# A change to a kernel

A Trainium2 kernel in Tile for eight cores. Each change is traced through the code before it is run; then its result is given, and at the end why.

## The inputs

From the reference program:

~~~python
D_MODEL = 2048
BATCH = 1
SEQ = 256
DEPTH = 1
CHUNK = 64
N_META = 16
ATT_HEADS = 16
ATT_HEAD_DIM = 128
ATT_WIDTH = ATT_HEADS * ATT_HEAD_DIM
CONV_WIDTH = D_MODEL
CONV_GROUPS = 16
CONV_K = 3
Q_BLOCK = 128
EPS = 1e-6
_IN_SIZES = (ATT_WIDTH, ATT_WIDTH, ATT_WIDTH, ATT_HEADS, ATT_WIDTH,
             CONV_WIDTH, CONV_WIDTH, CONV_WIDTH, CONV_WIDTH, D_MODEL, D_MODEL)
N_IN = 4 * ATT_WIDTH + ATT_HEADS + 4 * CONV_WIDTH + 2 * D_MODEL
kernel_name = "fox_shortconv_gated_hybrid_block"
_drawn_inputs = setup_float32
def setup_float32(seed: int = 0) -> dict:
    key = jax.random.key(0)
    ks = jax.random.split(key, 11)
    f32 = jnp.float32
    x = jax.random.normal(ks[0], (BATCH, SEQ, D_MODEL), f32)
    meta_tokens = jax.random.normal(ks[1], (N_META, D_MODEL), f32)
    norm_gain = 1.0 + 0.01 * jax.random.normal(ks[2], (DEPTH, D_MODEL), f32)
    w_in = jax.random.normal(ks[3], (DEPTH, D_MODEL, N_IN), f32) * D_MODEL ** -0.5
    b_f = (jnp.linspace(1.0, 6.0, ATT_HEADS, dtype=f32)[None, :]
           + 0.1 * jax.random.normal(ks[4], (DEPTH, ATT_HEADS), f32))
    conv_w = jax.random.normal(ks[5], (DEPTH, CONV_K, CONV_WIDTH), f32) * CONV_K ** -0.5
    w_att_o = jax.random.normal(ks[6], (DEPTH, ATT_WIDTH, D_MODEL), f32) * ATT_WIDTH ** -0.5
    w_conv_o = jax.random.normal(ks[7], (DEPTH, CONV_WIDTH, D_MODEL), f32) * CONV_WIDTH ** -0.5
    w_out = jax.random.normal(ks[8], (DEPTH, D_MODEL, D_MODEL), f32) * D_MODEL ** -0.5
    final_gain = 1.0 + 0.01 * jax.random.normal(ks[9], (D_MODEL,), f32)
    return {"x": x, "meta_tokens": meta_tokens, "norm_gain": norm_gain, "w_in": w_in,
            "b_f": b_f, "conv_w": conv_w, "w_att_o": w_att_o, "w_conv_o": w_conv_o,
            "w_out": w_out, "final_gain": final_gain}
def setup_float32(seed=0):
    import zlib
    import numpy as np
    out = dict(_drawn_inputs(seed))
    spreads = {}
    factors = {}
    for name, (base, spread) in spreads.items():
        noise = np.random.default_rng([zlib.crc32(name.encode()), seed]).standard_normal(out[name].shape)
        drawn = base * np.exp(spread * noise) if base else spread * noise
        out[name] = __import__('jax').numpy.asarray(drawn.astype(out[name].dtype))
    for name, factor in factors.items():
        out[name] = (out[name] * factor).astype(out[name].dtype)
    return out
def setup_inputs():
    return {k: jnp.asarray(v).astype(jnp.bfloat16) for k, v in setup_float32(0).items()}
~~~

## The kernel

This version passes the check below.

~~~python
import concourse.bass as bass
from concourse import mybir
from concourse.masks import make_causal_mask, make_identity, make_upper_triangular
AF = mybir.ActivationFunctionType
ALU = mybir.AluOpType
BF = mybir.dt.bfloat16
F32 = mybir.dt.float32
AX = mybir.AxisListType
D = 2048
KB = 16
NM = 16
L = 256
T = NM + L
EPS = 1e-6
OFF = dict(q=0, k=2048, v=4096, f=6144, z=6160, u=8208, gb=10256, gc=12304, zc=14352, ma=16400, mc=18448)
def input_shard_spec():
    r8 = ("core_a", "core_b", "hbm")
    return {
        "b_f": (None, r8),
        "conv_w": (None, None, r8),
        "w_att_o": (None, None, r8),
        "w_conv_o": (None, None, r8),
        "w_out": (None, None, r8),
        "final_gain": (r8,),
    }
def kernel(tc, ins, outs):
    nc = tc.nc
    ALL = [list(range(8))]
    out = outs[0]
    pid = nc.sync.partition_id()
    with (
        tc.sbuf_pool(name="const", bufs=1) as cp,
        tc.sbuf_pool(name="wts", bufs=1) as wp,
        tc.sbuf_pool(name="act", bufs=1) as ap_,
        tc.sbuf_pool(name="tmp", bufs=2) as tp,
        tc.psum_pool(name="psp", bufs=4) as psp,
        tc.psum_pool(name="psa", bufs=2) as psa,
        tc.psum_pool(name="pst", bufs=2) as pst,
    ):
        x = ins["x"]
        xr = ap_.tile([128, 2, D], BF, name="xr")
        mr = ap_.tile([NM, D], BF, name="mr")
        gc_rows = cp.tile([22, 128], BF, name="gc_rows")
        nc.scalar.dma_start(out=gc_rows[0:16, :], in_=ins["norm_gain"][0].rearrange("(a b) -> a b", b=128))
        nc.scalar.dma_start(out=gc_rows[16:22, :], in_=ins["conv_w"][0].rearrange("j (a b) -> (j a) b", b=128))
        for c in range(4):
            s = bass.ts(c, 512)
            nc.scalar.dma_start(out=xr[:, :, s], in_=x[0, :, s].rearrange("(t p) d -> p t d", p=128))
            if c == 0:
                nc.scalar.dma_start(out=mr[:], in_=ins["meta_tokens"][:, :])
        bfb = cp.tile([128, 2], BF, name="bfb")
        fgb = cp.tile([128, 256], BF, name="fgb")
        nc.gpsimd.dma_start(out=bfb[:], in_=ins["b_f"][0:1, :].to_broadcast([128, 2]))
        nc.gpsimd.dma_start(out=fgb[:], in_=ins["final_gain"][:].unsqueeze(0).to_broadcast([128, 256]))
        W = {}
        win = ins["w_in"][0].rearrange("(k p) n -> p k n", p=128)
        def load_w(key, n=256):
            ts_ = []
            for h in range(2):
                t = wp.tile([128, 8, n], BF, name=f"w_{key}{h}")
                step = 256 if n == 256 else 2
                nc.sync.dma_start(out=t[:], in_=win[:, 8 * h : 8 * h + 8, bass.ds(pid * step + OFF[key], n)])
                ts_.append(t)
            W[key] = ts_
        def load_o(key, src):
            ts_ = []
            v = src[0].rearrange("(k p) n -> p k n", p=128)
            for h in range(2):
                t = wp.tile([128, 8, 256], BF, name=f"w_{key}{h}")
                nc.sync.dma_start(out=t[:], in_=v[:, 8 * h : 8 * h + 8, :])
                ts_.append(t)
            W[key] = ts_
        load_w("v")
        with nc.allow_non_contiguous_dma(reason="two forget columns"):
            load_w("f", 2)
        for key in ("q", "k", "z", "u", "gc", "gb", "zc", "ma", "mc"):
            load_w(key)
        load_o("ao", ins["w_att_o"])
        load_o("co", ins["w_conv_o"])
        load_o("wo", ins["w_out"])
        xres = ap_.tile([128, 2, 256], BF, name="xres")
        nc.sync.dma_start(out=xres[:], in_=x[0, :, bass.ds(pid * 256, 256)].rearrange("(t p) d -> p t d", p=128))
        def wk(key, kb):
            return W[key][kb // 8][:, kb % 8, :]
        ident = cp.tile([128, 128], BF, name="ident")
        make_identity(nc, ident[:])
        maskneg = cp.tile([128, 128], BF, name="maskneg")
        make_causal_mask(nc, maskneg[:], mask_val=-1e30)
        tri = cp.tile([128, 256], BF, name="tri")
        nc.vector.memset(tri[:, 128:256], 1.0)
        make_upper_triangular(nc, tri[:, 0:128], val=1.0, diag=True)
        trim = cp.tile([NM, T], BF, name="trim")
        nc.vector.memset(trim[:, NM:T], 1.0)
        make_upper_triangular(nc, trim[:, 0:NM], val=1.0, diag=True)
        onesf = cp.tile([128, 128], F32, name="onesf")
        nc.vector.memset(onesf[:], 1.0)
        identf = cp.tile([128, 128], F32, name="identf")
        nc.vector.tensor_copy(out=identf[:], in_=ident[:])
        mhalf = cp.tile([128, 1], F32, name="mhalf")
        nc.vector.memset(mhalf[:], -0.5)
        gps = pst.tile([128, 22], BF, name="tr")
        nc.tensor.transpose(gps[:], gc_rows[:], ident[0:22, 0:22])
        gcv = cp.tile([128, 22], F32, name="gcv")
        nc.vector.tensor_copy(out=gcv[:], in_=gps[:])
        hT = ap_.tile([128, KB, T], BF, name="hT")
        for kb in range(KB):
            ps = psp.tile([128, T], BF, name="proj")
            c = bass.ts(kb, 128)
            nc.tensor.transpose(ps[:, NM : NM + 128], xr[:, 0, c], ident[:])
            nc.tensor.transpose(ps[:, NM + 128 : T], xr[:, 1, c], ident[:])
            nc.tensor.transpose(ps[:, 0:NM], mr[:, c], ident[0:NM, 0:NM])
            if kb % 3 == 2:
                nc.scalar.activation(hT[:, kb, :], ps[:], AF.Copy, scale=gcv[:, kb : kb + 1])
            else:
                nc.vector.tensor_scalar(out=hT[:, kb, :], in0=ps[:], scalar1=gcv[:, kb : kb + 1], scalar2=None, op0=ALU.mult)
        rows = [(mr[:], NM), (xr[:, 0, :], 128), (xr[:, 1, :], 128)]
        TOK = [(0, NM), (NM, 128), (NM + 128, 128)]
        rs = []
        junk_t = cp.tile([128, D], BF, name="sqj")
        bps = psa.tile([128, T], F32, name="att")
        for i, (src, n) in enumerate(rows):
            junk = junk_t[0:n, :]
            ss = cp.tile([n, 1], F32, name=f"ss{i}")
            nc.scalar.activation(junk, src, AF.Square, accum_out=ss[:])
            ms = cp.tile([n, 1], F32, name=f"ms{i}")
            nc.vector.tensor_scalar(out=ms[:], in0=ss[:], scalar1=1.0 / D, scalar2=EPS, op0=ALU.mult, op1=ALU.add)
            r = cp.tile([n, 1], F32, name=f"rs{i}")
            nc.gpsimd.tensor_tensor(out=r[:], in0=ms[:], in1=mhalf[0:n, :], op=ALU.pow)
            rs.append(r)
            dg = cp.tile([n, n], F32, name=f"dg{i}")
            nc.vector.tensor_scalar(out=dg[:], in0=identf[0:n, 0:n], scalar1=r[:], scalar2=None, op0=ALU.mult)
            o_, n_ = TOK[i]
            nc.tensor.matmul(bps[:, o_ : o_ + n_], lhsT=onesf[0:n, :], rhs=dg[:], start=True, stop=True)
        rsb = cp.tile([128, T], F32, name="rsb")
        nc.vector.tensor_copy(out=rsb[:], in_=bps[:])
        rsb2 = cp.tile([128, T], F32, name="rsb2")
        nc.vector.tensor_tensor(out=rsb2[:], in0=rsb[:], in1=rsb[:], op=ALU.mult)
        vs = []
        nlf = []
        for i, (o_, n) in enumerate(TOK):
            ps = psp.tile([n, 258], F32, name="proj")
            for kb in range(KB):
                nc.tensor.matmul(ps[:, 0:256], lhsT=hT[:, kb, o_ : o_ + n], rhs=wk("v", kb), start=(kb == 0), stop=False, skip_group_check=True)
                nc.tensor.matmul(ps[:, 256:258], lhsT=hT[:, kb, o_ : o_ + n], rhs=wk("f", kb), start=False, stop=(kb == KB - 1), skip_group_check=True)
            v = ap_.tile([n, 256], BF, name=f"v{i}")
            nc.scalar.activation(v[:], ps[:, 0:256], AF.Copy, scale=rs[i][:])
            vs.append(v)
            fl = cp.tile([n, 2], F32, name=f"fl{i}")
            nc.vector.scalar_tensor_tensor(out=fl[:], in0=ps[:, 256:258], scalar=rs[i][:], in1=bfb[0:n, :], op0=ALU.mult, op1=ALU.add)
            ab = cp.tile([n, 2], F32, name=f"ab{i}")
            nc.scalar.activation(ab[:], fl[:], AF.Abs)
            ex = cp.tile([n, 2], F32, name=f"ex{i}")
            nc.scalar.activation(ex[:], ab[:], AF.Exp, scale=-1.0)
            lnv = cp.tile([n, 2], F32, name=f"lnv{i}")
            nc.scalar.activation(lnv[:], ex[:], AF.Ln, bias=1.0)
            mx = cp.tile([n, 2], F32, name=f"mx{i}")
            nc.vector.tensor_scalar(out=mx[:], in0=fl[:], scalar1=-1.0, scalar2=0.0, op0=ALU.mult, op1=ALU.max)
            nl = cp.tile([n, 2], F32, name=f"nl{i}")
            nc.vector.tensor_tensor(out=nl[:], in0=mx[:], in1=lnv[:], op=ALU.add)
            hi = cp.tile([n, 2], BF, name=f"hi{i}")
            nc.vector.tensor_copy(out=hi[:], in_=nl[:])
            lo = cp.tile([n, 2], BF, name=f"lo{i}")
            nc.vector.tensor_tensor(out=lo[:], in0=nl[:], in1=hi[:], op=ALU.subtract)
            hib = cp.tile([n, 2, 128], BF, name=f"hib{i}")
            nc.vector.tensor_copy(out=hib[:], in_=hi[:].unsqueeze(2).to_broadcast([n, 2, 128]))
            lob = cp.tile([n, 2, 128], BF, name=f"lob{i}")
            nc.vector.tensor_copy(out=lob[:], in_=lo[:].unsqueeze(2).to_broadcast([n, 2, 128]))
            nlf.append((hib, lob))
        def proj(key, j, lo, n):
            ps = psp.tile([128, n], F32, name="proj")
            for kb in range(KB):
                nc.tensor.matmul(ps[:], lhsT=wk(key, kb)[:, bass.ts(j, 128)], rhs=hT[:, kb, lo : lo + n], start=(kb == 0), stop=(kb == KB - 1))
            return ps
        qT = ap_.tile([128, 2, L], BF, name="qT")
        kT = ap_.tile([128, 2, T], BF, name="kT")
        for j in range(2):
            ps = proj("q", j, NM, L)
            nc.vector.scalar_tensor_tensor(out=qT[:, j, :], in0=ps[:], scalar=128.0 ** -0.5, in1=rsb[:, NM:T], op0=ALU.mult, op1=ALU.mult)
        for j in range(2):
            ps = proj("k", j, 0, T)
            nc.vector.tensor_tensor(out=kT[:, j, :], in0=ps[:], in1=rsb[:], op=ALU.mult)
        probs = {}
        for h in range(2):
            for qt in range(2):
                kn = NM + 128 * (qt + 1)
                s = psa.tile([128, T], F32, name="att")
                nc.tensor.matmul(s[:, 0:kn], lhsT=qT[:, h, bass.ts(qt, 128)], rhs=kT[:, h, 0:kn], start=True, stop=False, skip_group_check=True)
                for part in range(2):
                    nc.tensor.matmul(s[:, 0:kn], lhsT=nlf[0][part][:, h, :], rhs=trim[:, 0:kn], start=False, stop=False, skip_group_check=True)
                    nc.tensor.matmul(s[:, NM:kn], lhsT=nlf[1][part][:, h, :], rhs=tri[:, 0 : kn - NM], start=False, stop=False, skip_group_check=True)
                    if qt == 1:
                        nc.tensor.matmul(s[:, NM + 128 : kn], lhsT=nlf[2][part][:, h, :], rhs=tri[:, 0:128], start=False, stop=False, skip_group_check=True)
                nc.tensor.matmul(s[:, kn - 128 : kn], lhsT=ident[:], rhs=maskneg[:], start=False, stop=True, skip_group_check=True)
                nm = tp.tile([128, 1], F32, name="nm")
                nc.vector.tensor_reduce(out=nm[:], in_=s[:, 0:kn], op=ALU.max, axis=AX.X, negate=True)
                p = tp.tile([128, T], BF, name="p")
                sm = tp.tile([128, 1], F32, name="sm")
                nc.scalar.activation(p[:, 0:kn], s[:, 0:kn], AF.Exp, bias=nm[:], accum_out=sm[:])
                ri = tp.tile([128, 1], F32, name="ri")
                nc.vector.reciprocal(out=ri[:], in_=sm[:])
                pn = ap_.tile([128, T], BF, name=f"pn{h}{qt}")
                nc.vector.tensor_scalar(out=pn[:, 0:kn], in0=p[:, 0:kn], scalar1=ri[:], scalar2=None, op0=ALU.mult)
                probs[h, qt] = pn
        oT = ap_.tile([128, 2, L], BF, name="oT")
        for h in range(2):
            for qt in range(2):
                pn = probs[h, qt]
                nk = qt + 2
                tps = pst.tile([128, 3, 128], BF, name="tr")
                for i in range(nk):
                    o_, n = TOK[i]
                    nc.tensor.transpose(tps[0:n, i, :], pn[:, o_ : o_ + n], ident[:])
                pT = tp.tile([128, 3, 128], BF, name="pT")
                nc.vector.tensor_copy(out=pT[0:NM, 0, :], in_=tps[0:NM, 0, :])
                nc.vector.tensor_copy(out=pT[:, 1:nk, :], in_=tps[:, 1:nk, :])
                ops = psa.tile([128, 128], F32, name="att")
                for i in range(nk):
                    o_, n = TOK[i]
                    nc.tensor.matmul(ops[:], lhsT=vs[i][:, bass.ts(h, 128)], rhs=pT[0:n, i, :], start=(i == 0), stop=(i == nk - 1))
                nc.scalar.activation(oT[:, h, bass.ts(qt, 128)], ops[:], AF.Copy)
        a_mine = ap_.tile([128, 2, L], BF, name="a_mine")
        c_mine = ap_.tile([128, 2, L], BF, name="c_mine")
        a_all = ap_.tile([128, 8, 2, L], BF, name="a_all")
        c_all = ap_.tile([128, 8, 2, L], BF, name="c_all")
        m_mine = [ap_.tile([128, 2, 128], BF, name=f"m_mine{t}") for t in range(2)]
        m_all = [ap_.tile([128, 8, 2, 128], BF, name=f"m_all{t}") for t in range(2)]
        o_mine = [ap_.tile([128, 258], BF, name=f"o_mine{t}") for t in range(2)]
        o_all = [ap_.tile([128, 8, 258], BF, name=f"o_all{t}") for t in range(2)]
        with tc.collective(
            replica_groups=ALL,
            shared_outs=[a_all[:], c_all[:]] + [t[:] for t in m_all] + [t[:] for t in o_all],
            sems=6,
        ) as cc:
            def gather(slot, every, mine, pat):
                inc = cc.remote_dma_broadcast_einops(every, mine, remote_sem=cc.sems[slot], repeat=pat)
                cc.wait_inc(cc.sems[slot], inc, acquire=[every])
            def silu_gate(ps, o_):
                zs = tp.tile([128, L], F32, name="zs", tag="f32t", bufs=10)
                nc.vector.tensor_tensor(out=zs[:], in0=ps[:], in1=rsb[:, NM:T], op=ALU.mult)
                sg = tp.tile([128, L], F32, name="sg", tag="f32t", bufs=10)
                nc.scalar.activation(sg[:], zs[:], AF.Sigmoid)
                gz = tp.tile([128, L], F32, name="gz", tag="f32t", bufs=10)
                nc.vector.tensor_tensor(out=gz[:], in0=zs[:], in1=sg[:], op=ALU.mult)
                nc.vector.tensor_tensor(out=o_[0], in0=o_[1], in1=gz[:], op=ALU.mult)
            for j in range(2):
                ps = proj("z", j, NM, L)
                silu_gate(ps, (a_mine[:, j, :], oT[:, j, :]))
            gather(0, a_all[:], a_mine[:], "R p j t -> S p R j t")
            for j in range(2):
                pu = proj("u", j, NM - 2, L + 2)
                pg = proj("gc", j, NM - 2, L + 2)
                t1 = tp.tile([128, L + 2], F32, name="t1", tag="f32t", bufs=10)
                nc.vector.tensor_tensor(out=t1[:], in0=pu[:], in1=rsb2[:, NM - 2 : T], op=ALU.mult)
                cu = tp.tile([128, L + 2], F32, name="cu", tag="f32t", bufs=10)
                nc.vector.tensor_tensor(out=cu[:], in0=pg[:], in1=t1[:], op=ALU.mult)
                cw = [gcv[:, 16 + 2 * i + j : 17 + 2 * i + j] for i in range(3)]
                acc = tp.tile([128, L], F32, name="acc", tag="f32t", bufs=10)
                nc.vector.tensor_scalar(out=acc[:], in0=cu[:, 0:L], scalar1=cw[0], scalar2=None, op0=ALU.mult)
                acc2 = tp.tile([128, L], F32, name="acc2", tag="f32t", bufs=10)
                nc.vector.scalar_tensor_tensor(out=acc2[:], in0=cu[:, 1 : L + 1], scalar=cw[1], in1=acc[:], op0=ALU.mult, op1=ALU.add)
                acc3 = tp.tile([128, L], F32, name="acc3", tag="f32t", bufs=10)
                nc.vector.scalar_tensor_tensor(out=acc3[:], in0=cu[:, 2 : L + 2], scalar=cw[2], in1=acc2[:], op0=ALU.mult, op1=ALU.add)
                acc4 = tp.tile([128, L], F32, name="acc4", tag="f32t", bufs=10)
                nc.vector.tensor_tensor(out=acc4[:], in0=acc3[:], in1=rsb[:, NM:T], op=ALU.mult)
                pb = proj("gb", j, NM, L)
                acc5 = tp.tile([128, L], F32, name="acc5", tag="f32t", bufs=10)
                nc.vector.tensor_tensor(out=acc5[:], in0=pb[:], in1=acc4[:], op=ALU.mult)
                pz = proj("zc", j, NM, L)
                silu_gate(pz, (c_mine[:, j, :], acc5[:]))
            gather(1, c_all[:], c_mine[:], "R p j t -> S p R j t")
            sgm = {}
            for key in ("ma", "mc"):
                for j in range(2):
                    ps = proj(key, j, NM, L)
                    zs = tp.tile([128, L], F32, name="zs", tag="f32t", bufs=10)
                    nc.vector.tensor_tensor(out=zs[:], in0=ps[:], in1=rsb[:, NM:T], op=ALU.mult)
                    sg = ap_.tile([128, L], F32, name=f"sg_{key}{j}")
                    nc.scalar.activation(sg[:], zs[:], AF.Sigmoid)
                    sgm[key, j] = sg
            def branch(key, every, j, t):
                ps = psp.tile([128, 128], F32, name="proj")
                for kb in range(KB):
                    nc.tensor.matmul(ps[:], lhsT=wk(key, kb)[:, bass.ts(j, 128)], rhs=every[:, kb // 2, kb % 2, bass.ts(t, 128)], start=(kb == 0), stop=(kb == KB - 1))
                return ps
            for t in range(2):
                ts_ = bass.ts(t, 128)
                yas = []
                for j in range(2):
                    ya = branch("ao", a_all, j, t)
                    y1 = tp.tile([128, 128], F32, name="y1")
                    nc.vector.tensor_tensor(out=y1[:], in0=ya[:], in1=sgm["ma", j][:, ts_], op=ALU.mult)
                    yas.append(y1)
                for j in range(2):
                    yc = branch("co", c_all, j, t)
                    y2 = tp.tile([128, 128], F32, name="y2")
                    nc.vector.tensor_tensor(out=y2[:], in0=yc[:], in1=sgm["mc", j][:, ts_], op=ALU.mult)
                    nc.vector.tensor_tensor(out=m_mine[t][:, j, :], in0=yas[j][:], in1=y2[:], op=ALU.add)
                gather(2 + t, m_all[t][:], m_mine[t][:], "R p j t -> S p R j t")
            for t in range(2):
                ps = psp.tile([128, 256], F32, name="proj")
                for kb in range(KB):
                    nc.tensor.matmul(ps[:], lhsT=m_all[t][:, kb // 2, kb % 2, :], rhs=wk("wo", kb), start=(kb == 0), stop=(kb == KB - 1))
                r = tp.tile([128, 256], F32, name="r", tag="f32t", bufs=10)
                nc.vector.tensor_tensor(out=r[:], in0=ps[:], in1=xres[:, t, :], op=ALU.add)
                junk = tp.tile([128, 256], F32, name="rj", tag="f32t", bufs=10)
                sso = tp.tile([128, 1], F32, name="sso")
                nc.scalar.activation(junk[:], r[:], AF.Square, accum_out=sso[:])
                nc.vector.tensor_copy(out=o_mine[t][:, 256:257], in_=sso[:])
                nc.vector.tensor_tensor(out=o_mine[t][:, 257:258], in0=sso[:], in1=o_mine[t][:, 256:257], op=ALU.subtract)
                nc.vector.tensor_tensor(out=o_mine[t][:, 0:256], in0=r[:], in1=fgb[:], op=ALU.mult)
                gather(4 + t, o_all[t][:], o_mine[t][:], "R p c -> S p R c")
            fo_all = ap_.tile([128, 2, D], BF, name="fo_all", tag="xr")
            for t in range(2):
                st = tp.tile([128, 1], F32, name="st")
                nc.vector.tensor_reduce(out=st[:], in_=o_all[t][:, :, 256:258], op=ALU.add, axis=AX.XY)
                ms = tp.tile([128, 1], F32, name="fms")
                nc.vector.tensor_scalar(out=ms[:], in0=st[:], scalar1=1.0 / D, scalar2=EPS, op0=ALU.mult, op1=ALU.add)
                rf = tp.tile([128, 1], F32, name="rf")
                nc.gpsimd.tensor_tensor(out=rf[:], in0=ms[:], in1=mhalf[:], op=ALU.pow)
                fo = fo_all[:, t, :].rearrange("p (a b) -> p a b", a=8)
                nc.vector.tensor_scalar(out=fo[:, 0:5, :], in0=o_all[t][:, 0:5, 0:256], scalar1=rf[:], scalar2=None, op0=ALU.mult)
                nc.scalar.activation(fo[:, 5:8, :], o_all[t][:, 5:8, 0:256], AF.Copy, scale=rf[:])
                nc.sync.dma_start(out=out[0, bass.ts(t, 128), :], in_=fo_all[:, t, :])
~~~

## The check

Each version is built for the chip and then run in the instruction-level simulator with its race detector on. The run must end, and the outputs must be finite and agree with the reference within bounds. A version can fail by a data race, a semaphore race, a deadlock, NaN or inf, wrong values, a read of memory that it has not written, or a refusal by the build. The simulator fills memory that was never written with NaN and refuses most reads of bytes that still belong to an earlier tile. Tile gives a tile its slot at its first write; tiles of one tag take their slots in the order in which the code first writes them, while other ready work may be reordered; a deadlock over slots is found when the kernel is built. The race detector takes semaphore waits and drains, with what follows from them, as order. Queue order serves between TensorE's matmuls and transposes, except in the row-tile case below; on another engine it does not order a compute instruction's write after an earlier compute instruction's read, whatever the distance. It also counts as data races, when nothing orders them, two engines on one PSUM bank and 32-partition quadrant, reads included; two matmuls from different row tiles of one tiling mode into one bank and quadrant; and two Pool instructions in which different Q7 cores both read or both write the same 16 partitions, the cores being counted from each operand's start partition. A wait on an engine's compute instruction covers its earlier compute instructions. Most reads of SBUF or PSUM bytes last written under another tensor's name are refused, padding included.

## Change 1, to the kernel above

~~~diff
--- before.py
+++ after.py
@@ -1,6 +1,6 @@
 import concourse.bass as bass
 from concourse import mybir
-from concourse.masks import make_causal_mask, make_identity, make_upper_triangular
+from concourse.masks import make_causal_mask, make_identity
 AF = mybir.ActivationFunctionType
 ALU = mybir.AluOpType
 BF = mybir.dt.bfloat16
@@ -33,6 +33,7 @@
         tc.sbuf_pool(name="wts", bufs=1) as wp,
         tc.sbuf_pool(name="act", bufs=1) as ap_,
         tc.sbuf_pool(name="tmp", bufs=2) as tp,
+        tc.tile_pool(name="dram", bufs=1, space=bass.MemoryType.DRAM) as dp,
         tc.psum_pool(name="psp", bufs=4) as psp,
         tc.psum_pool(name="psa", bufs=2) as psa,
         tc.psum_pool(name="pst", bufs=2) as pst,
@@ -40,111 +41,139 @@
         x = ins["x"]
         xr = ap_.tile([128, 2, D], BF, name="xr")
         mr = ap_.tile([NM, D], BF, name="mr")
-        gc_rows = cp.tile([22, 128], BF, name="gc_rows")
-        nc.scalar.dma_start(out=gc_rows[0:16, :], in_=ins["norm_gain"][0].rearrange("(a b) -> a b", b=128))
-        nc.scalar.dma_start(out=gc_rows[16:22, :], in_=ins["conv_w"][0].rearrange("j (a b) -> (j a) b", b=128))
+        gc_rows = cp.tile([16, 128], BF, name="gc_rows")
+        nc.gpsimd.dma_start(out=gc_rows[:], in_=ins["norm_gain"][0].rearrange("(a b) -> a b", b=128))
         for c in range(4):
             s = bass.ts(c, 512)
             nc.scalar.dma_start(out=xr[:, :, s], in_=x[0, :, s].rearrange("(t p) d -> p t d", p=128))
             if c == 0:
                 nc.scalar.dma_start(out=mr[:], in_=ins["meta_tokens"][:, :])
+        nc.scalar.preload_act_table_set("natural_log_exp_and_others")
         bfb = cp.tile([128, 2], BF, name="bfb")
         fgb = cp.tile([128, 256], BF, name="fgb")
         nc.gpsimd.dma_start(out=bfb[:], in_=ins["b_f"][0:1, :].to_broadcast([128, 2]))
         nc.gpsimd.dma_start(out=fgb[:], in_=ins["final_gain"][:].unsqueeze(0).to_broadcast([128, 256]))
         W = {}
         win = ins["w_in"][0].rearrange("(k p) n -> p k n", p=128)
-        def load_w(key, n=256):
-            ts_ = []
-            for h in range(2):
-                t = wp.tile([128, 8, n], BF, name=f"w_{key}{h}")
-                step = 256 if n == 256 else 2
-                nc.sync.dma_start(out=t[:], in_=win[:, 8 * h : 8 * h + 8, bass.ds(pid * step + OFF[key], n)])
-                ts_.append(t)
-            W[key] = ts_
+        issued = []
+        def wdma(out_, in_):
+            d = nc.sync.dma_start(out=out_, in_=in_)
+            if len(issued) >= 3:
+                tc.add_manual_dep(d.ins, issued[-3].ins.name, mybir.DependencyInfo(mybir.DependencyClass.Sync, mybir.DependencyReason.DATA), reason="weight stream depth")
+            issued.append(d)
+        def wtile(key, h):
+            if key not in W:
+                n = 258 if key == "v" else 256
+                W[key] = [wp.tile([128, 8, n], BF, name=f"w_{key}{i}") for i in range(2)]
+            return W[key][h]
+        def load_w(key, h):
+            t = wtile(key, h)
+            wdma(t[:, :, 0:256], win[:, 8 * h : 8 * h + 8, bass.ds(pid * 256 + OFF[key], 256)])
+            if key == "v":
+                with nc.allow_non_contiguous_dma(reason="two forget columns"):
+                    wdma(t[:, :, 256:258], win[:, 8 * h : 8 * h + 8, bass.ds(pid * 2 + OFF["f"], 2)])
         def load_o(key, src):
-            ts_ = []
             v = src[0].rearrange("(k p) n -> p k n", p=128)
             for h in range(2):
-                t = wp.tile([128, 8, 256], BF, name=f"w_{key}{h}")
-                nc.sync.dma_start(out=t[:], in_=v[:, 8 * h : 8 * h + 8, :])
-                ts_.append(t)
-            W[key] = ts_
-        load_w("v")
-        with nc.allow_non_contiguous_dma(reason="two forget columns"):
-            load_w("f", 2)
-        for key in ("q", "k", "z", "u", "gc", "gb", "zc", "ma", "mc"):
-            load_w(key)
+                wdma(wtile(key, h)[:], v[:, 8 * h : 8 * h + 8, :])
+        for h in range(2):
+            for key in ("q", "k"):
+                load_w(key, h)
+        for key in ("v", "z", "u", "gc", "gb", "zc", "ma", "mc"):
+            for h in range(2):
+                load_w(key, h)
         load_o("ao", ins["w_att_o"])
         load_o("co", ins["w_conv_o"])
         load_o("wo", ins["w_out"])
         xres = ap_.tile([128, 2, 256], BF, name="xres")
-        nc.sync.dma_start(out=xres[:], in_=x[0, :, bass.ds(pid * 256, 256)].rearrange("(t p) d -> p t d", p=128))
+        wdma(xres[:], x[0, :, bass.ds(pid * 256, 256)].rearrange("(t p) d -> p t d", p=128))
         def wk(key, kb):
             return W[key][kb // 8][:, kb % 8, :]
+        warm = cp.tile([128, 512], BF, name="warm", tag="sqjB")
+        nc.vector.memset(warm[:], 0.0)
+        wps = psa.tile([128, 512], F32, name="att")
+        for i in range(9):
+            nc.tensor.matmul(wps[:], lhsT=warm[:, 0:128], rhs=warm[:], start=True, stop=True)
         ident = cp.tile([128, 128], BF, name="ident")
         make_identity(nc, ident[:])
-        maskneg = cp.tile([128, 128], BF, name="maskneg")
-        make_causal_mask(nc, maskneg[:], mask_val=-1e30)
-        tri = cp.tile([128, 256], BF, name="tri")
-        nc.vector.memset(tri[:, 128:256], 1.0)
-        make_upper_triangular(nc, tri[:, 0:128], val=1.0, diag=True)
-        trim = cp.tile([NM, T], BF, name="trim")
-        nc.vector.memset(trim[:, NM:T], 1.0)
-        make_upper_triangular(nc, trim[:, 0:NM], val=1.0, diag=True)
-        onesf = cp.tile([128, 128], F32, name="onesf")
-        nc.vector.memset(onesf[:], 1.0)
+        mm = cp.tile([128, T], BF, name="mm")
+        nc.vector.memset(mm[:, 0 : T - 128], 0.0)
+        make_causal_mask(nc, mm[:, T - 128 : T], mask_val=-1e30)
+        ones1 = cp.tile([128, T], F32, name="ones1")
+        nc.vector.memset(ones1[:], 1.0)
+        mhalf = cp.tile([128, 1], F32, name="mhalf")
+        nc.vector.memset(mhalf[:], -0.5)
         identf = cp.tile([128, 128], F32, name="identf")
         nc.vector.tensor_copy(out=identf[:], in_=ident[:])
-        mhalf = cp.tile([128, 1], F32, name="mhalf")
-        nc.vector.memset(mhalf[:], -0.5)
-        gps = pst.tile([128, 22], BF, name="tr")
-        nc.tensor.transpose(gps[:], gc_rows[:], ident[0:22, 0:22])
-        gcv = cp.tile([128, 22], F32, name="gcv")
-        nc.vector.tensor_copy(out=gcv[:], in_=gps[:])
+        gps = pst.tile([128, 16], BF, name="tr")
+        nc.tensor.transpose(gps[:], gc_rows[:], ident[0:16, 0:16])
+        gv = cp.tile([128, 16], F32, name="gv")
+        nc.vector.tensor_copy(out=gv[:], in_=gps[:])
         hT = ap_.tile([128, KB, T], BF, name="hT")
-        for kb in range(KB):
-            ps = psp.tile([128, T], BF, name="proj")
-            c = bass.ts(kb, 128)
-            nc.tensor.transpose(ps[:, NM : NM + 128], xr[:, 0, c], ident[:])
-            nc.tensor.transpose(ps[:, NM + 128 : T], xr[:, 1, c], ident[:])
-            nc.tensor.transpose(ps[:, 0:NM], mr[:, c], ident[0:NM, 0:NM])
-            if kb % 3 == 2:
-                nc.scalar.activation(hT[:, kb, :], ps[:], AF.Copy, scale=gcv[:, kb : kb + 1])
+        for kp in range(KB // 2):
+            ps = psp.tile([128, 2, T], BF, name="proj")
+            for e in range(2):
+                c = bass.ts(2 * kp + e, 128)
+                nc.tensor.transpose(ps[:, e, NM : NM + 128], xr[:, 0, c], ident[:])
+                nc.tensor.transpose(ps[:, e, NM + 128 : T], xr[:, 1, c], ident[:])
+                nc.tensor.transpose(ps[:, e, 0:NM], mr[:, c], ident[0:NM, 0:NM])
+            if kp % 8 in (1, 3, 6):
+                for e in range(2):
+                    kb = 2 * kp + e
+                    nc.scalar.activation(hT[:, kb, :], ps[:, e, :], AF.Copy, scale=gv[:, kb : kb + 1])
             else:
-                nc.vector.tensor_scalar(out=hT[:, kb, :], in0=ps[:], scalar1=gcv[:, kb : kb + 1], scalar2=None, op0=ALU.mult)
-        rows = [(mr[:], NM), (xr[:, 0, :], 128), (xr[:, 1, :], 128)]
+                nc.vector.tensor_tensor(out=hT[:, 2 * kp : 2 * kp + 2, :], in0=ps[:], in1=gv[:, 2 * kp : 2 * kp + 2].unsqueeze(2).to_broadcast([128, 2, T]), op=ALU.mult)
+        def proj(key, j, lo, n, split=None):
+            ps = psp.tile([128, n], F32, name="proj")
+            for kb in range(KB):
+                nc.tensor.matmul(ps[:], lhsT=wk(key, kb)[:, bass.ts(j, 128)], rhs=hT[:, kb, lo : lo + n], start=(kb == 0), stop=(kb == KB - 1))
+            return ps
+        qk = [("q", 0, NM, L), ("q", 1, NM, L), ("k", 0, 0, T), ("k", 1, 0, T)]
+        qkp = [psp.tile([128, n], F32, name="proj") for (_, _, _, n) in qk]
+        for h in range(2):
+            for (key, j, lo, n), ps in zip(qk, qkp):
+                for kb in range(8 * h, 8 * h + 8):
+                    nc.tensor.matmul(ps[:], lhsT=wk(key, kb)[:, bass.ts(j, 128)], rhs=hT[:, kb, lo : lo + n], start=(kb == 0), stop=(kb == KB - 1))
+        rows = [(xr[:, 0, :], 128), (xr[:, 1, :], 128), (mr[:], NM)]
         TOK = [(0, NM), (NM, 128), (NM + 128, 128)]
-        rs = []
-        junk_t = cp.tile([128, D], BF, name="sqj")
+        rs = {}
         bps = psa.tile([128, T], F32, name="att")
-        for i, (src, n) in enumerate(rows):
-            junk = junk_t[0:n, :]
+        junk_t = [cp.tile([128, D], BF, name="sqjA"), cp.tile([128, D], BF, name="sqjB")]
+        for (src, n), i in zip(rows, (1, 2, 0)):
             ss = cp.tile([n, 1], F32, name=f"ss{i}")
-            nc.scalar.activation(junk, src, AF.Square, accum_out=ss[:])
+            if i == 2:
+                nc.vector.scalar_tensor_tensor(out=junk_t[1][0:n, :], in0=src, scalar=1.0, in1=src, op0=ALU.mult, op1=ALU.mult, accum_out=ss[:])
+            else:
+                nc.scalar.activation(junk_t[0][0:n, :], src, AF.Square, accum_out=ss[:])
             ms = cp.tile([n, 1], F32, name=f"ms{i}")
             nc.vector.tensor_scalar(out=ms[:], in0=ss[:], scalar1=1.0 / D, scalar2=EPS, op0=ALU.mult, op1=ALU.add)
             r = cp.tile([n, 1], F32, name=f"rs{i}")
             nc.gpsimd.tensor_tensor(out=r[:], in0=ms[:], in1=mhalf[0:n, :], op=ALU.pow)
-            rs.append(r)
+            rs[i] = r
             dg = cp.tile([n, n], F32, name=f"dg{i}")
             nc.vector.tensor_scalar(out=dg[:], in0=identf[0:n, 0:n], scalar1=r[:], scalar2=None, op0=ALU.mult)
             o_, n_ = TOK[i]
-            nc.tensor.matmul(bps[:, o_ : o_ + n_], lhsT=onesf[0:n, :], rhs=dg[:], start=True, stop=True)
+            nc.tensor.matmul(bps[:, o_ : o_ + n_], lhsT=ones1[0:n, 0:128], rhs=dg[:], start=True, stop=True)
         rsb = cp.tile([128, T], F32, name="rsb")
         nc.vector.tensor_copy(out=rsb[:], in_=bps[:])
         rsb2 = cp.tile([128, T], F32, name="rsb2")
         nc.vector.tensor_tensor(out=rsb2[:], in0=rsb[:], in1=rsb[:], op=ALU.mult)
-        vs = []
-        nlf = []
-        for i, (o_, n) in enumerate(TOK):
+        qT = ap_.tile([128, 2, L], BF, name="qT")
+        kT = ap_.tile([128, 2, T], BF, name="kT")
+        for j in range(2):
+            nc.vector.scalar_tensor_tensor(out=qT[:, j, :], in0=qkp[j][:], scalar=128.0 ** -0.5, in1=rsb[:, NM:T], op0=ALU.mult, op1=ALU.mult)
+        for j in range(2):
+            nc.vector.tensor_tensor(out=kT[:, j, :], in0=qkp[2 + j][:], in1=rsb[:], op=ALU.mult)
+        vs = {}
+        scr = dp.tile([2, T], F32, name="scr")
+        for i in (1, 2, 0):
+            o_, n = TOK[i]
             ps = psp.tile([n, 258], F32, name="proj")
             for kb in range(KB):
-                nc.tensor.matmul(ps[:, 0:256], lhsT=hT[:, kb, o_ : o_ + n], rhs=wk("v", kb), start=(kb == 0), stop=False, skip_group_check=True)
-                nc.tensor.matmul(ps[:, 256:258], lhsT=hT[:, kb, o_ : o_ + n], rhs=wk("f", kb), start=False, stop=(kb == KB - 1), skip_group_check=True)
+                nc.tensor.matmul(ps[:], lhsT=hT[:, kb, o_ : o_ + n], rhs=wk("v", kb), start=(kb == 0), stop=(kb == KB - 1))
             v = ap_.tile([n, 256], BF, name=f"v{i}")
             nc.scalar.activation(v[:], ps[:, 0:256], AF.Copy, scale=rs[i][:])
-            vs.append(v)
+            vs[i] = v
             fl = cp.tile([n, 2], F32, name=f"fl{i}")
             nc.vector.scalar_tensor_tensor(out=fl[:], in0=ps[:, 256:258], scalar=rs[i][:], in1=bfb[0:n, :], op0=ALU.mult, op1=ALU.add)
             ab = cp.tile([n, 2], F32, name=f"ab{i}")
@@ -157,45 +186,33 @@
             nc.vector.tensor_scalar(out=mx[:], in0=fl[:], scalar1=-1.0, scalar2=0.0, op0=ALU.mult, op1=ALU.max)
             nl = cp.tile([n, 2], F32, name=f"nl{i}")
             nc.vector.tensor_tensor(out=nl[:], in0=mx[:], in1=lnv[:], op=ALU.add)
-            hi = cp.tile([n, 2], BF, name=f"hi{i}")
-            nc.vector.tensor_copy(out=hi[:], in_=nl[:])
-            lo = cp.tile([n, 2], BF, name=f"lo{i}")
-            nc.vector.tensor_tensor(out=lo[:], in0=nl[:], in1=hi[:], op=ALU.subtract)
-            hib = cp.tile([n, 2, 128], BF, name=f"hib{i}")
-            nc.vector.tensor_copy(out=hib[:], in_=hi[:].unsqueeze(2).to_broadcast([n, 2, 128]))
-            lob = cp.tile([n, 2, 128], BF, name=f"lob{i}")
-            nc.vector.tensor_copy(out=lob[:], in_=lo[:].unsqueeze(2).to_broadcast([n, 2, 128]))
-            nlf.append((hib, lob))
-        def proj(key, j, lo, n):
-            ps = psp.tile([128, n], F32, name="proj")
-            for kb in range(KB):
-                nc.tensor.matmul(ps[:], lhsT=wk(key, kb)[:, bass.ts(j, 128)], rhs=hT[:, kb, lo : lo + n], start=(kb == 0), stop=(kb == KB - 1))
-            return ps
-        qT = ap_.tile([128, 2, L], BF, name="qT")
-        kT = ap_.tile([128, 2, T], BF, name="kT")
-        for j in range(2):
-            ps = proj("q", j, NM, L)
-            nc.vector.scalar_tensor_tensor(out=qT[:, j, :], in0=ps[:], scalar=128.0 ** -0.5, in1=rsb[:, NM:T], op0=ALU.mult, op1=ALU.mult)
-        for j in range(2):
-            ps = proj("k", j, 0, T)
-            nc.vector.tensor_tensor(out=kT[:, j, :], in0=ps[:], in1=rsb[:], op=ALU.mult)
+            with nc.allow_non_contiguous_dma(reason="forget gates to rows"):
+                nc.gpsimd.dma_start(out=scr[:, o_ : o_ + n].rearrange("h t -> t h"), in_=nl[:])
+        z_ps = [proj("z", j, NM, L) for j in range(2)]
+        nlb = cp.tile([128, 2, T], F32, name="nlb")
+        nc.gpsimd.dma_start(out=nlb[:], in_=scr[:].rearrange("h t -> (h t)").unsqueeze(0).to_broadcast([128, 2 * T]).rearrange("p (h t) -> p h t", h=2))
+        cum = cp.tile([128, 2, T], F32, name="cum")
+        bias = {}
+        for h in range(2):
+            nc.vector.tensor_tensor_scan(out=cum[:, h, :], data0=ones1[:], data1=nlb[:, h, :], initial=0.0, op0=ALU.mult, op1=ALU.add)
+            for qt in range(2):
+                kn = NM + 128 * (qt + 1)
+                b = cp.tile([128, kn], F32, name=f"bias{h}{qt}")
+                nc.gpsimd.tensor_tensor(out=b[:], in0=cum[:, h, 0:kn], in1=mm[:, T - kn : T], op=ALU.add)
+                bias[h, qt] = b
         probs = {}
         for h in range(2):
             for qt in range(2):
                 kn = NM + 128 * (qt + 1)
                 s = psa.tile([128, T], F32, name="att")
-                nc.tensor.matmul(s[:, 0:kn], lhsT=qT[:, h, bass.ts(qt, 128)], rhs=kT[:, h, 0:kn], start=True, stop=False, skip_group_check=True)
-                for part in range(2):
-                    nc.tensor.matmul(s[:, 0:kn], lhsT=nlf[0][part][:, h, :], rhs=trim[:, 0:kn], start=False, stop=False, skip_group_check=True)
-                    nc.tensor.matmul(s[:, NM:kn], lhsT=nlf[1][part][:, h, :], rhs=tri[:, 0 : kn - NM], start=False, stop=False, skip_group_check=True)
-                    if qt == 1:
-                        nc.tensor.matmul(s[:, NM + 128 : kn], lhsT=nlf[2][part][:, h, :], rhs=tri[:, 0:128], start=False, stop=False, skip_group_check=True)
-                nc.tensor.matmul(s[:, kn - 128 : kn], lhsT=ident[:], rhs=maskneg[:], start=False, stop=True, skip_group_check=True)
+                nc.tensor.matmul(s[:, 0:kn], lhsT=qT[:, h, bass.ts(qt, 128)], rhs=kT[:, h, 0:kn], start=True, stop=True)
+                sb = tp.tile([128, T], F32, name="sb")
+                nc.vector.tensor_tensor(out=sb[:, 0:kn], in0=s[:, 0:kn], in1=bias[h, qt][:], op=ALU.add)
                 nm = tp.tile([128, 1], F32, name="nm")
-                nc.vector.tensor_reduce(out=nm[:], in_=s[:, 0:kn], op=ALU.max, axis=AX.X, negate=True)
+                nc.vector.tensor_reduce(out=nm[:], in_=sb[:, 0:kn], op=ALU.max, axis=AX.X, negate=True)
                 p = tp.tile([128, T], BF, name="p")
                 sm = tp.tile([128, 1], F32, name="sm")
-                nc.scalar.activation(p[:, 0:kn], s[:, 0:kn], AF.Exp, bias=nm[:], accum_out=sm[:])
+                nc.scalar.activation(p[:, 0:kn], sb[:, 0:kn], AF.Exp, bias=nm[:], accum_out=sm[:])
                 ri = tp.tile([128, 1], F32, name="ri")
                 nc.vector.reciprocal(out=ri[:], in_=sm[:])
                 pn = ap_.tile([128, T], BF, name=f"pn{h}{qt}")
@@ -218,6 +235,12 @@
                     o_, n = TOK[i]
                     nc.tensor.matmul(ops[:], lhsT=vs[i][:, bass.ts(h, 128)], rhs=pT[0:n, i, :], start=(i == 0), stop=(i == nk - 1))
                 nc.scalar.activation(oT[:, h, bass.ts(qt, 128)], ops[:], AF.Copy)
+        cps = pst.tile([128, 6], BF, name="tr")
+        cw_rows = cp.tile([6, 128], BF, name="cw_rows")
+        nc.gpsimd.dma_start(out=cw_rows[:], in_=ins["conv_w"][0].rearrange("j (a b) -> (j a) b", b=128))
+        nc.tensor.transpose(cps[:], cw_rows[:], ident[0:6, 0:6])
+        cwv = cp.tile([128, 6], F32, name="cwv")
+        nc.vector.tensor_copy(out=cwv[:], in_=cps[:])
         a_mine = ap_.tile([128, 2, L], BF, name="a_mine")
         c_mine = ap_.tile([128, 2, L], BF, name="c_mine")
         a_all = ap_.tile([128, 8, 2, L], BF, name="a_all")
@@ -235,47 +258,47 @@
                 inc = cc.remote_dma_broadcast_einops(every, mine, remote_sem=cc.sems[slot], repeat=pat)
                 cc.wait_inc(cc.sems[slot], inc, acquire=[every])
             def silu_gate(ps, o_):
-                zs = tp.tile([128, L], F32, name="zs", tag="f32t", bufs=10)
+                zs = tp.tile([128, L], F32, name="zs", tag="f32t", bufs=8)
                 nc.vector.tensor_tensor(out=zs[:], in0=ps[:], in1=rsb[:, NM:T], op=ALU.mult)
-                sg = tp.tile([128, L], F32, name="sg", tag="f32t", bufs=10)
+                sg = tp.tile([128, L], F32, name="sg", tag="f32t", bufs=8)
                 nc.scalar.activation(sg[:], zs[:], AF.Sigmoid)
-                gz = tp.tile([128, L], F32, name="gz", tag="f32t", bufs=10)
+                gz = tp.tile([128, L], F32, name="gz", tag="f32t", bufs=8)
                 nc.vector.tensor_tensor(out=gz[:], in0=zs[:], in1=sg[:], op=ALU.mult)
                 nc.vector.tensor_tensor(out=o_[0], in0=o_[1], in1=gz[:], op=ALU.mult)
             for j in range(2):
-                ps = proj("z", j, NM, L)
-                silu_gate(ps, (a_mine[:, j, :], oT[:, j, :]))
+                silu_gate(z_ps[j], (a_mine[:, j, :], oT[:, j, :]))
             gather(0, a_all[:], a_mine[:], "R p j t -> S p R j t")
             for j in range(2):
                 pu = proj("u", j, NM - 2, L + 2)
                 pg = proj("gc", j, NM - 2, L + 2)
-                t1 = tp.tile([128, L + 2], F32, name="t1", tag="f32t", bufs=10)
+                t1 = tp.tile([128, L + 2], F32, name="t1", tag="f32t", bufs=8)
                 nc.vector.tensor_tensor(out=t1[:], in0=pu[:], in1=rsb2[:, NM - 2 : T], op=ALU.mult)
-                cu = tp.tile([128, L + 2], F32, name="cu", tag="f32t", bufs=10)
+                cu = tp.tile([128, L + 2], F32, name="cu", tag="f32t", bufs=8)
                 nc.vector.tensor_tensor(out=cu[:], in0=pg[:], in1=t1[:], op=ALU.mult)
-                cw = [gcv[:, 16 + 2 * i + j : 17 + 2 * i + j] for i in range(3)]
-                acc = tp.tile([128, L], F32, name="acc", tag="f32t", bufs=10)
+                cw = [cwv[:, 2 * i + j : 2 * i + j + 1] for i in range(3)]
+                acc = tp.tile([128, L], F32, name="acc", tag="f32t", bufs=8)
                 nc.vector.tensor_scalar(out=acc[:], in0=cu[:, 0:L], scalar1=cw[0], scalar2=None, op0=ALU.mult)
-                acc2 = tp.tile([128, L], F32, name="acc2", tag="f32t", bufs=10)
+                acc2 = tp.tile([128, L], F32, name="acc2", tag="f32t", bufs=8)
                 nc.vector.scalar_tensor_tensor(out=acc2[:], in0=cu[:, 1 : L + 1], scalar=cw[1], in1=acc[:], op0=ALU.mult, op1=ALU.add)
-                acc3 = tp.tile([128, L], F32, name="acc3", tag="f32t", bufs=10)
+                acc3 = tp.tile([128, L], F32, name="acc3", tag="f32t", bufs=8)
                 nc.vector.scalar_tensor_tensor(out=acc3[:], in0=cu[:, 2 : L + 2], scalar=cw[2], in1=acc2[:], op0=ALU.mult, op1=ALU.add)
-                acc4 = tp.tile([128, L], F32, name="acc4", tag="f32t", bufs=10)
+                acc4 = tp.tile([128, L], F32, name="acc4", tag="f32t", bufs=8)
                 nc.vector.tensor_tensor(out=acc4[:], in0=acc3[:], in1=rsb[:, NM:T], op=ALU.mult)
                 pb = proj("gb", j, NM, L)
-                acc5 = tp.tile([128, L], F32, name="acc5", tag="f32t", bufs=10)
+                acc5 = tp.tile([128, L], F32, name="acc5", tag="f32t", bufs=8)
                 nc.vector.tensor_tensor(out=acc5[:], in0=pb[:], in1=acc4[:], op=ALU.mult)
                 pz = proj("zc", j, NM, L)
                 silu_gate(pz, (c_mine[:, j, :], acc5[:]))
             gather(1, c_all[:], c_mine[:], "R p j t -> S p R j t")
             sgm = {}
+            sg_all = cp.tile([128, 4, L], F32, name="sg_all", tag="sqjA")
             for key in ("ma", "mc"):
                 for j in range(2):
                     ps = proj(key, j, NM, L)
-                    zs = tp.tile([128, L], F32, name="zs", tag="f32t", bufs=10)
+                    zs = tp.tile([128, L], F32, name="zs", tag="f32t", bufs=8)
                     nc.vector.tensor_tensor(out=zs[:], in0=ps[:], in1=rsb[:, NM:T], op=ALU.mult)
-                    sg = ap_.tile([128, L], F32, name=f"sg_{key}{j}")
-                    nc.scalar.activation(sg[:], zs[:], AF.Sigmoid)
+                    sg = sg_all[:, 2 * (key == "mc") + j, :]
+                    nc.scalar.activation(sg, zs[:], AF.Sigmoid)
                     sgm[key, j] = sg
             def branch(key, every, j, t):
                 ps = psp.tile([128, 128], F32, name="proj")
@@ -300,9 +323,9 @@
                 ps = psp.tile([128, 256], F32, name="proj")
                 for kb in range(KB):
                     nc.tensor.matmul(ps[:], lhsT=m_all[t][:, kb // 2, kb % 2, :], rhs=wk("wo", kb), start=(kb == 0), stop=(kb == KB - 1))
-                r = tp.tile([128, 256], F32, name="r", tag="f32t", bufs=10)
+                r = tp.tile([128, 256], F32, name="r", tag="f32t", bufs=8)
                 nc.vector.tensor_tensor(out=r[:], in0=ps[:], in1=xres[:, t, :], op=ALU.add)
-                junk = tp.tile([128, 256], F32, name="rj", tag="f32t", bufs=10)
+                junk = tp.tile([128, 256], F32, name="rj", tag="f32t", bufs=8)
                 sso = tp.tile([128, 1], F32, name="sso")
                 nc.scalar.activation(junk[:], r[:], AF.Square, accum_out=sso[:])
                 nc.vector.tensor_copy(out=o_mine[t][:, 256:257], in_=sso[:])
~~~

### Trace

1. The diff in order, without judgement.
 - Import drops `make_upper_triangular`. A DRAM pool `dp` is added.
 - `gc_rows` becomes [16,128] on the gpsimd queue. `preload_act_table_set` is added.
 - Weight loads go through `wdma`, with an edge to the third earlier load. `w_v` becomes 258 wide and absorbs `w_f`.
 - `warm` (tag `sqjB`) and nine matmuls into an `att` bank are added.
 - `mm` and `ones1` replace `maskneg`, `tri`, `trim` and `onesf`.
 - hT is built in pairs. q and k are projected before the norms, into four `proj` banks.
 - Row statistics go in order 1, 2, 0, one of them on VectorE.
 - Forget gates go through DRAM `scr` to `nlb`, a scan and `bias`. `z_ps` moves early.
 - Scores are one matmul plus `sb`. `cwv` is made after attention.
 - `f32t` goes from 10 slots to 8. `sg_all` takes tag `sqjA`.

2. SBUF space, per partition, 32-byte rounding.
 - Weights: 13 keys × 2 × 4096 = 106496, plus 2 × 32 for the wider v: 106560.
 - Act: xr 8192, mr 4096, xres 1024, hT 8704, v 1536, qT 1024, kT 1088, pn 2176, oT 1024, a/c_mine 2048, a/c_all 16384, m_mine 1024, m_all 8192, o_mine 1088, o_all 8256: 65856.
 - Tmp: p 1088, pT 1536, f32t 8 × 1056 = 8448, y1 and y2 2048, sb 2176, seven small tags 448: 15744.
 - Const: the two sqj slots 8192, bias 3328, nlb and cum 4352, rsb pair 2176, dg 1088, ones1 1088, mm 544, identf 512, fgb 512, gc_rows, ident and cw_rows 768, and 1024 of small tiles: 23584.
 - The sum is 211744. The Trainium skill's SBUF page gives about 208 KiB usable on trn2, 212992. It fits with about 1,200 bytes left; narrow, but positive.

3. PSUM banks: 4 + 2 + 2 = 8. The transpose tile [128,2,272] bf16 is 1088 bytes, one bank. Its pieces start at 0, 32 and 288 bytes and again from 544, all 4-byte aligned with even counts, so the 2-byte transposes land where addressed. `wps` is 2048 bytes, exactly a bank.

4. Can the four held q/k banks deadlock? First writes go q0, q1, k0, k1 after the eight transpose tiles, whose readers need only `gv`. The q/k tiles are released by qT and kT, which need `rsb`. `rsb` needs `bps`, an `att` tile, and statistics of xr and mr. None of these needs a `proj` slot. The v tiles come next and need slots freed by qT and kT. No cycle.

5. Interleaving: for h=0, kb 0..7 of each of four groups; for h=1, kb 8..15. `start` is at kb 0 only, and the groups lie in four separate banks, so no zero region of one clears another's bits. The last kb is 15 with `stop`.

6. z held early: `z_ps` takes two `proj` slots until `silu_gate`. Between them attention uses only `att` and `tr`. Then u and gc use the other two. Nothing after z is needed for the gate except oT. This closes.

7. Tag `sqjB`: `warm` is first written, read by nine matmuls, then released; `junk_t[1]` is only written, never read. Tag `sqjA`: junk is write-only, `sg_all` is 4 × 256 × 4 = 4096 bytes, the size of the junk. Each of its four slices is written by a Sigmoid before its multiply. No foreign bytes are read.

8. Row statistics: pairs are (xr0,1), (xr1,2), (mr,0), so sizes 128, 128, 16 match TOK. `rs` and `vs` are dictionaries keyed by i. The VectorE form computes (src × 1) × src with an `accum_out`, an fp32 sum expected as the accumulator's meaning; both inputs start at partition 0. `bps` columns 16:144, 144:272 and 0:16 are disjoint; each `start=True` clears bits, not data.

9. Forget path. `nl` [n,2] goes to `scr[:, o_:o_+n]` as "t h": columns 16:144, 144:272, 0:16 for both heads, so all 544 elements are written before `nlb` reads. Both sides of the order live on a Tile DRAM tile, so the read waits for the three completions; queue order is not relied on. The broadcast view is 128 × 544, split to [128,2,272]; shapes agree. The store has 4-byte runs under the non-contiguous allowance.

10. Scan values: state = 1 × state + nl, the inclusive cumulative sum over keys. The old triangular matmuls (trim, tri with diagonal) gave the same sum over tokens up to the key. Equal in value, now fp32 instead of hi+lo.

11. Mask: qt=0 has kn=144 and reads `mm[:,128:272]`, 16 zeros then the 128 triangle. qt=1 has kn=272 and reads all: 144 zeros, then the triangle. Both put it on the last 128 keys. The Pool add takes only SBUF operands starting at partition 0, so the Q7 core split is the same as for the mask writer. `sb` reads one PSUM input and one SBUF input; max and Exp read 0:kn, just written.

12. `wdma`: load i gets an edge to load i−3, for example v's first load (index 4) to index 1. The dependent is the first argument and the predecessor is given by name. Edges go backward in program order, so no cycle. The v tile's two loads write columns 0:256 and 256:258, disjoint, and the matmul reads all 258.

13. `f32t` with 8: the conv body writes t1, cu, acc, acc2..acc5, zs, sg, gz. The longest distance to a last reader is cu to acc3 and acc5 to the final multiply after gz, three or so. The ninth tile reuses t1's slot, free since cu. No deadlock.

14. `cwv`: [6,128] transposed to [128,6], an even count. Index 2i+j matches rows (j a). `gv` broadcasts per kb along T, correct for hT. The preload precedes Copy, Square, Abs, Exp and Ln; the build places a load for any function outside the set, Sigmoid included.

15. Weighing: no certain fault appears. The narrowest places are the about 1,200 spare bytes and the DRAM round trip of `scr`; the riskiest new access is the `nlb` read, closed by Tile's ordering of the DRAM tile after its three writes. The forecast is a pass.

Verdict before the run: it passes the check (chance of passing: 80 in 100).

### Result

The version passed the check.

## Why change 1 passed

A near version deadlocked:

~~~text
concourse.bass_interp.DeadlockException: Deadlock detected!
Tile proj_399 (needed by I-400, InstMatmult from kernel.py::173) is waiting for a slot of tag 'proj' (without tag= or offset=, a tile's tag is its name) of pool 'psp' (bufs=4); all of that tag's slots are held by proj_290, proj_291, proj_292, proj_293.
Tile warm_189 (needed by I-190, InstMemset from kernel.py::93) is waiting for a slot of tag 'warm' (without tag= or offset=, a tile's tag is its name) of pool 'act' (bufs=1); all of that tag's slots are held by xres_187.
If the tiles on a line above must be live at the same time, raise bufs= for their tag or give some of them another tag.
[cut]
~~~

From that version to this one:

~~~diff
--- before.py
+++ after.py
@@ -86,9 +86,9 @@
         load_o("co", ins["w_conv_o"])
         load_o("wo", ins["w_out"])
-        xres = ap_.tile([128, 2, 256], BF, name="xres", tag="warm")
+        xres = ap_.tile([128, 2, 256], BF, name="xres")
         wdma(xres[:], x[0, :, bass.ds(pid * 256, 256)].rearrange("(t p) d -> p t d", p=128))
         def wk(key, kb):
             return W[key][kb // 8][:, kb % 8, :]
-        warm = ap_.tile([128, 512], BF, name="warm", tag="warm")
+        warm = cp.tile([128, 512], BF, name="warm", tag="sqjB")
         nc.vector.memset(warm[:], 0.0)
         wps = psa.tile([128, 512], F32, name="att")
~~~

The place where the near version broke is the slot given to `warm`. Here `warm = cp.tile([128, 512], BF, name="warm", tag="sqjB")` is first written before the junk tile of that tag, is read only by the nine warm-up matmuls, and is then released.

In the near version `warm` shared a single slot with `xres`, whose DMA is written earlier and whose last reader, `in1=xres[:, t, :]`, stands near the kernel's end. The message shows the `warm` memset waiting for a slot held by `xres_187`.

From the code, the rest of the cycle is likely this. `wps` is the first `att` tile, and tiles of one tag are first written in code order, so `bps` cannot be written. Without `bps` there is no `rsb`, so `qT` and `kT` never read the four q/k banks. Those fit `proj_290` to `proj_293`, which the message says hold every `proj` slot while `proj_399` waits. The later work that would read `xres` depends on these slots.

The deciding rule comes from the message and the tool's slot rule: a tile must not wait for the slot of an earlier tile whose release depends on that tile.

The trace in hindsight. The forecast was right. Step 7 decided it: `warm` is "first written, read by nine matmuls, then released", so its slot does not depend on late work. Step 4 correctly finds no `proj` cycle, though it does not mention that `wps` precedes `bps` in tag `att`. Recounted: the SBUF sum is 211744 bytes with about 1,200 spare, and `sg_all` is 4096 bytes. Step 8 rested on the expected meaning of `accum_out`, and step 9 on Tile ordering the `scr` read after its three writes. The passing run settles both for the checker, as well as the narrow space total. No run on a chip is shown: not run.

To carry over. When a warm-up or scratch tile is given another tile's tag, check which of the two is written first and whether the holder's last reader depends, through other tags' slot order, on the tile that waits.
